# A change to a kernel

A Trainium2 kernel in raw Bass. Each change is traced through the code before it is run; then its result is given, and at the end why.

## The inputs

From the reference program:

~~~python
D_MODEL = 1024
BATCH = 1
SEQ = 512
DEPTH = 1
D_MIX = D_MODEL
D_REC = D_MIX // 2
D_ATT = D_MIX - D_REC
N_LRU_BLOCKS = 8
LRU_BLOCK = D_REC // N_LRU_BLOCKS
LRU_C = 8.0
CONV_WIDTH = 4
HEAD_DIM = 64
N_HEADS = D_ATT // HEAD_DIM
DILATED_PATTERNS = ((128, 1), (512, 4), (2048, 16))
ROPE_THETA = 10000.0
NORM_EPS = 1e-6
NEG_INF = -1e30
D_IN_PROJ = 2 * D_REC + 4 * D_ATT
SPLIT_IDX = (D_REC, 2 * D_REC, 2 * D_REC + D_ATT, 2 * D_REC + 2 * D_ATT, 2 * D_REC + 3 * D_ATT)
DEPTH_2 = 2
GRID_W = 64
CTX_LEN = 256
Q_BLOCK = 128
EPS = 1e-6
N_MOD = 6
A_HEADS = D_MODEL // 256
A_VDIM = 2 * HEAD_DIM
B_HEADS = D_MODEL // 128
B_KV_HEADS = B_HEADS // 4
B_GROUP = B_HEADS // B_KV_HEADS
A_Q = A_HEADS * 2 * HEAD_DIM
A_K = A_HEADS * 2 * HEAD_DIM
A_V = A_HEADS * A_VDIM
B_Q = B_HEADS * HEAD_DIM
B_K = B_KV_HEADS * HEAD_DIM
B_V = B_KV_HEADS * HEAD_DIM
EVEN_SPLITS = [A_Q, A_Q + A_K, A_Q + A_K + A_V, A_Q + A_K + A_V + B_Q, A_Q + A_K + A_V + B_Q + B_K]
MLA_NOPE = 64
def setup_inputs(seed=0):
    out = dict(first_inputs(seed))
    for name, value in second_inputs(seed + 1).items():
        if name != "x":
            out[name + "_2"] = value
    return out
def setup_inputs(seed=0):
    import zlib
    import numpy as np
    out = dict(_drawn_inputs(seed))
    spreads = {}
    factors = {'conv_b': 4.05,
     'b_rg_a': 8.0,
     'b_rg_x': 8.0,
     'b_ada_2': 4.578,
     'norm_mix_2': 3.808,
     'a_qk_norm_2': 6.244,
     'diff_lambda_2': 4.528,
     'a_subln_2': 2.972,
     'b_qk_norm_2': 8.0,
     'mla_q_norm_2': 8.0,
     'mla_kv_norm_2': 5.1,
     'mla_qk_norm_2': 8.0}
    for name, (base, spread) in spreads.items():
        noise = np.random.default_rng([zlib.crc32(name.encode()), seed]).standard_normal(out[name].shape)
        drawn = base * np.exp(spread * noise) if base else spread * noise
        out[name] = __import__('jax').numpy.asarray(drawn.astype(out[name].dtype))
    for name, factor in factors.items():
        out[name] = (out[name] * factor).astype(out[name].dtype)
    return out
~~~

## The kernel

This version passes the check below. Parts that the changes do not touch are left out, as marked.

~~~python
from contextlib import ExitStack
import numpy as np
import concourse.bass as bass
from concourse import mybir
ALU = mybir.AluOpType
ACT = mybir.ActivationFunctionType
F32 = mybir.dt.float32
FR = mybir.dt.float32r
I32 = mybir.dt.int32
U32 = mybir.dt.uint32
AX = mybir.AxisListType.X
D = 1024
# ... lines 13 to 18 left out
MAGIC = 12582912.0
TWO_PI = 6.283185307179586
# ... lines 21 to 27 stand in the diff
_n = 0
for _name, _k in ROWS:
    ROW_AT[_name] = _n
# ... lines 31 to 36 stand in the diff
    c = ((d >= 0) & (d <= 128)).astype(int) + ((d >= 0) & (d % 4 == 0)) + ((d >= 0) & (d % 16 == 0))
    mask = np.where(c > 0, 0.0, -1e30) + np.log(np.maximum(c, 1))
    sel = np.zeros((4, 32, 3, 128), np.float32)
    sel[:, 0, 0] = 1
    sel[:, 1, 1] = 1
    sel[:, 0, 2, 0:64] = 1
    sel[:, 1, 2, 64:96] = 1
    half = np.arange(32, dtype=np.float32) / np.float32(32)
    inv = (10000.0 ** (-half.astype(np.float64))).astype(np.float32)[None]
    def grid(dim):
# ... lines 47 to 49 left out
        row, col = (t // 64).astype(np.float32), (t % 64).astype(np.float32)
        ar, ac = (row[:, None] * f).astype(np.float64), (col[:, None] * f).astype(np.float64)
# ... lines 52 to 60 left out
        self.sems, self.n, self.found, self.bank = {}, {}, {}, {}
# ... lines 62 to 65 left out
    def up(self, name, *key, by=1):
        n = self.n[name] = self.n.get(name, 0) + by
        self.found[(name, *key)] = n
        return self.sem(name), by
# ... lines 70 to 75 left out
class Engine:
    def __init__(self, name, engine, counts):
        self.name, self.e, self.c, self.seen = name, engine, counts, {}
    def up(self, name, *key, by=1):
        return self.c.up(name, *key, by=by)
    def read(self, *label):
        return self.c.sem(f"read{self.c.bank[label][0]}"), 1
    def bank_of(self, label):
        return self.c.bank[label][0]
    def wait_ge(self, name, *key):
        if name == "read":
            b, v = self.c.bank[key]
            name = f"read{b}"
        elif name == "full":
            name = f"full{self.c.bank[key][0]}"
            v = self.c.value(name, key)
        else:
            v = self.c.value(name, key)
        if self.seen.get(name, 0) < v:
            self.e.wait_ge(self.c.sem(name), v)
            self.seen[name] = v
# ... lines 97 to 99 left out
    def fill(self, b, *label):
        n = self.n.get(b, 0)
        if n and self.e.seen.get(f"read{b}", 0) < n:
            self.e.e.wait_ge(self.c.sem(f"read{b}"), n)
            self.e.seen[f"read{b}"] = n
        self.n[b] = n + 1
        self.c.bank[label] = (b, n + 1)
        return b
    def full(self, *label):
        return self.e.up(f"full{self.c.bank[label][0]}", *label)
def program(nc, T, out, known):
    ctx = ExitStack()
    with ctx:
        C = Counts(nc, ctx, known)
        v, s, g, pe, sp = nc.vector, nc.scalar, nc.gpsimd, nc.tensor, nc.sync
        V, S, G, P, Q = (Engine("V", v, C), Engine("S", s, C), Engine("G", g, C), Engine("P", pe, C),
                         Engine("Q", sp, C))
        K = Banks(P, C)
        arena = nc.sbuf_tensor("AR", [128, 207 * 256], F32)
        AR = arena.__enter__()
        arena.__exit__(None, None, None)
        ctx.enter_context(nc.sbuf_tensor("gap0", [128, 87 * 256], F32))
        RX = ctx.enter_context(nc.sbuf_tensor("RX", [128, 3200], FR))
        RA = ctx.enter_context(nc.sbuf_tensor("RA", [128, 1664], FR))
        ctx.enter_context(nc.sbuf_tensor("gap1", [128, 40 * 256 - 4864], F32))
        RW = [ctx.enter_context(nc.sbuf_tensor(f"RW{i}", [128, 4096], FR)) for i in range(3)]
        PS = ctx.enter_context(nc.psum_tensor("PS", [128, 8, 512], F32))
        psf = PS[:].rearrange("p b n -> p (b n)")
        def bank(b):
            return PS[:, b, :]
        class Region:
            def __init__(self, kb, size):
                self.at, self.end = int(kb * 256), int((kb + size) * 256)
            def take(self, n, parts=128, dt=F32):
                a = AR[0:parts, self.at:self.at + n]
                self.at += n
                assert self.at <= self.end, (self.at, self.end)
                return a if dt == F32 else a.bitcast(dt)
        X = AR[:, 0:4096].rearrange("p (j d) -> p j d", j=4)
        CX = AR[:, 4096:6144].rearrange("p (j d) -> p j d", j=2)
        XALL = AR[:, 0:6144].rearrange("p (j d) -> p j d", j=6)
        GB = [AR[:, (24 + 4 * i) * 256:(28 + 4 * i) * 256] for i in range(4)]
        MS = Region(40, 4)
        RB0, RB1 = (AR[:, (44 + 4 * i) * 256:(48 + 4 * i) * 256] for i in range(2))
        M = Region(52, 11)
        XN0, H0, F0 = 63 * 256, 87 * 256, 111 * 256
        SLOT = [AR[:, (175 + 16 * i) * 256:(191 + 16 * i) * 256] for i in range(2)]
        SLOT += [AR[:, (111 + 16 * i) * 256:(127 + 16 * i) * 256] for i in range(2)]
        XN6 = AR[:, XN0:XN0 + 24 * 256].rearrange("p (j d) -> p j d", j=6)
        HT6 = AR[:, H0:H0 + 24 * 256].rearrange("p (c t) -> p c t", c=8)
# ... lines 150 to 156 stand in the diff
            st_at[0] += n
            assert st_at[0] <= 480
            return a
        ident, sel, mask, inv = M.take(128), M.take(384), M.take(512), M.take(32)
        gq, gm = M.take(256), M.take(192)
        rows = AR[0:NROWS, H0:H0 + 128]
        WAX = AR[:, H0 + 4096:H0 + 5120].rearrange("p (a c n) -> p a c n", a=2, c=4)
        pos_i = AR[0:4, H0 + 5120:H0 + 5248].bitcast(I32)
# ... lines 165 to 171 stand in the diff
        cosb, sinb = M.take(128).rearrange("p (j f) -> p j f", j=4), M.take(128).rearrange("p (j f) -> p j f", j=4)
        lamc = M.take(8)
        QP = [[M.take(128) for _ in range(2)] for _ in range(2)]
        wrt = M.take(128).rearrange("p (k e) -> p k e", e=16)
        IDX = M.take(16, 96, U32)
        GT = M.take(16, 96)
        MSC = M.take(104)
        nlam = lamc[:, 5:6]
        def col(name, i=0, n=None):
            a = ROW_AT[name] + i
            return COL[:, a:a + (n or 1)]
        LOADS, LOAD_AT, rr = [], {}, [0]
# ... lines 184 to 188 left out
        def cyc(key, src, shape, slots):
            add(key, src, shape, slots[rr[0] % len(slots)])
            rr[0] += 1
        def colchunk(key, w, n0, n1, slots):
            cyc(key, w[:, n0:n1].rearrange("(c p) n -> p c n", p=128), (w.shape[0] // 128, n1 - n0), slots)
        three, two = [0, 1, 2], [0, 1]
        def ada_loads(l, js, slots):
            w = T["w_ada"][0] if l < 0 else T["w_ada_2"][l]
# ... lines 197 to 214 stand in the diff
        ada_loads(-1, [2], two)
        ada_loads(0, [0, 1, 2], two)
        for i in range(2):
            colchunk(("wout", i), T["w_out"][0], i * 512, i * 512 + 512, two)
        for i, (a, b) in enumerate(EVEN_CH):
            colchunk(("even", i), T["w_in_even_2"][0], a, b, two)
# ... lines 221 to 268 left out
        def act_rstd(tag):
# ... lines 270 to 273 left out
            s.activation(y, y, ACT.Exp, scale=-0.5).then_inc(*S.up("rs_y", tag))
# ... lines 275 to 282 left out
            V.wait_ge("rs")
            v.tensor_tensor(y, y, b, ALU.mult).then_inc(*V.up("rs", tag))
# ... lines 285 to 291 stand in the diff
            if j == 2:
                return [(1, 0, 128), (2, 1, 128)] if l == 0 else [(1, 0, 128)]
# ... lines 294 to 296 left out
                e.wait_ge("full", "adab", l, j, ada_groups(l, j)[-1][0], 1)
            else:
                e.wait_ge("full", "adat", l, j)
        def sp_bias(l, j):
            n = BIAS_ROW.index((l, j))
            Mm = 1 if l < 0 else 2
# ... lines 303 to 310 left out
        def pe_ada_mm(l, j, h, b, k0=0, k1=8):
# ... lines 312 to 322 left out
        def pe_ada_end(l, j, b):
            Mm = 1 if l < 0 else 2
            P.wait_ge("d2", "x")
            P.wait_ge("read", "ada", l, j, 0)
            P.wait_ge("read", "ada", l, j, 1)
            if j in (2, 5):
                for gi, si, np_ in ada_groups(l, j):
                    for h in range(2):
                        K.fill(b, "adab", l, j, gi, h)
                        pe.matmul(bank(b)[0:np_, :], sel[:, 128 * si:128 * si + np_], RB1[:, 512 * h:512 * h + 512],
                                  start=True, stop=True).then_inc(*K.full("adab", l, j, gi, h))
# ... lines 334 to 341 stand in the diff
            if n:
                ada_row_used(V, *ADA[n - 1])
            V.wait_ge("full", "ada", l, j, h)
            src, dst = bank(V.bank_of(("ada", l, j, h))), RB1[:, 512 * h:512 * h + 512]
            if j in (2, 5):
                V.wait_ge("bias", l, j)
                v.tensor_tensor(dst, RB0[:, 512 * h:512 * h + 512], src, ALU.add).then_inc(*V.read("ada", l, j, h))
            else:
                v.tensor_copy(dst, src).then_inc(*V.read("ada", l, j, h))
        def dve_ada_end(l, j):
            Mm = 1 if l < 0 else 2
            if j in (2, 5):
                for gi, si, np_ in ada_groups(l, j):
                    for h in range(2):
                        dst = GB[gi][0:np_, 512 * h:512 * h + 512]
                        V.wait_ge("full", "adab", l, j, gi, h)
                        src = bank(V.bank_of(("adab", l, j, gi, h)))[0:np_, :]
                        if l < 0:
                            V.wait_ge("d2", "x")
                            v.tensor_tensor(dst, src, dst, ALU.mult).then_inc(*V.read("adab", l, j, gi, h))
                        else:
                            v.tensor_copy(dst, src).then_inc(*V.read("adab", l, j, gi, h))
# ... lines 364 to 367 left out
                V.wait_ge("read", "hT", "ne", 7, 0)
                V.wait_ge("read", "hT", "nc", 7, 0)
# ... lines 370 to 383 stand in the diff
                        .then_inc(*V.up("mod", l, j, m_))
        def pe_ada(l, j, b):
# ... lines 386 to 392 left out
        NORM = {"n1": (X, XN6, 4, 0, -1, (0, 1)), "nc": (CX, XN6[:, 4:6, :], 2, 4, 0, (0, 1)),
# ... lines 394 to 423 left out
        def hT_wait(e, tag, c=7):
            n = len(HTP[tag])
            e.wait_ge("read", "hT", tag, c, 0)
            if n == 2:
                e.wait_ge("read", "hT", tag, c, 1)
# ... lines 429 to 435 stand in the diff
                for pi, (j0, nj, m_) in enumerate(HTP[tag]):
                    b = K.fill(4 + n % 2, "hT", tag, c, pi)
# ... lines 438 to 444 stand in the diff
        def mod_wait(e, tag):
            l, (j0, j1) = NORM[tag][4:6]
            e.wait_ge("read", "adat", l, j0)
# ... lines 448 to 502 left out
        def pe_attn(A, fill=None):
            n = len(A.units)
            for step in range(n + 4):
                if step < n:
                    i, u = step, A.units[step]
                    p0, nk = 2 * (i % 2), u["nk"]
# ... lines 509 to 563 left out
        def act_attn(A, fill=None):
# ... lines 565 to 612 left out
        def dve_attn(A, fill=None):
# ... lines 614 to 679 left out
        def act_outproj(key, OT, scale_blk):
            for k, (c, j0, nj) in enumerate(ot_parts(OUTP[key])):
                if k % 2 == 0:
                    S.wait_ge("full", "ot", key, k)
                    src = bank(S.bank_of(("ot", key, k)))[:, 0:128 * nj]
                    dst = OT[:, c, 128 * j0:128 * (j0 + nj)]
# ... lines 686 to 689 left out
        def dve_outproj(key, OT, scale_blk, tmps, l):
            nts = OUTP[key]
            for k, (c, j0, nj) in enumerate(ot_parts(nts)):
                if k % 2:
                    V.wait_ge("full", "ot", key, k)
                    src = bank(V.bank_of(("ot", key, k)))[:, 0:128 * nj]
                    dst = OT[:, c, 128 * j0:128 * (j0 + nj)]
# ... lines 697 to 712 left out
        def pool_outproj(key, tmps):
            n = 0
            for h in range(2):
                for j in range(OUTP[key]):
                    dst = XALL[:, j, 512 * h:512 * h + 512]
# ... lines 718 to 722 left out
        def act_loads():
# ... lines 724 to 743 left out
            for i, (nm, r) in enumerate((("a_qk_norm_2", 0), ("a_qk_norm_2", 1), ("b_qk_norm_2", 0),
                                         ("b_qk_norm_2", 1))):
                s.dma_start(gq[:, 64 * i:64 * i + 64], T[nm][0, r].partition_broadcast(128))\
                    .then_inc(*S.up("d1", "x", by=16))
            s.dma_start(gm, T["mla_qk_norm_2"][0].rearrange("a b -> (a b)").partition_broadcast(128))\
                .then_inc(*S.up("d1", "x", by=16))
            s.dma_start(dlam, T["diff_lambda_2"][0].rearrange("a b -> (a b)").partition_broadcast(128))\
                .then_inc(*S.up("d1", "x", by=16))
            for j in range(2):
                s.dma_start(CX[:, j, :], T["ctx_2"][0, 128 * j:128 * j + 128, :]).then_inc(*S.up("d1", "x", by=16))
# ... lines 754 to 763 stand in the diff
            P.wait_ge("d0", "x")
            K.fill(7, "col")
            pe.transpose(bank(7)[:, 0:NROWS], rows, ident[0:NROWS, 0:NROWS]).then_inc(*K.full("col"))
# ... lines 767 to 776 stand in the diff
            s.activation(sa16, col("c_2", 0, 16), ACT.Exp, scale=-1.0).then_inc(*S.up("silu_e", "c2"))
        def dve_silu():
            V.wait_ge("full", "col")
            v.tensor_copy(COL, bank(7)[:, 0:NROWS]).then_inc(*V.read("col"))
            V.wait_ge("slz", 0)
            for key, a, src, dst, n in (("c", sa8, col("c", 0, 8), sl[:, :, 0], 8),
                                        ("c2", sa16, col("c_2", 0, 16), s16, 16)):
# ... lines 784 to 801 left out
        pcol = st(4)
# ... lines 803 to 948 left out
                    v.tensor_scalar(dst, dst, 0.5, 0.5, ALU.mult, ALU.add).then_inc(*V.up("gate", c, a))
# ... lines 950 to 1246 left out
        HEADS = {0: (8, 0, 0), 1: (8, 1, 4), 3: (8, 2, 8), 4: (2, 3, 12)}
# ... lines 1248 to 1264 left out
        def pe_even():
            nb_ = 0
            for kind, *ij in EVEN:
# ... lines 1268 to 1281 left out
                elif kind == "ht":
                    i, j = ij
                    U_ = STG[HNS.index((i, j)) % 2][1]
# ... lines 1285 to 1369 left out
        for j in range(6):
            k0, nk = (0, 768) if j < 4 else (512, 256)
# ... lines 1372 to 1379 left out
        for j in range(6):
            k0, nk = (0, 768) if j < 4 else (512, 256)
# ... lines 1382 to 1421 left out
        def dve_gsc():
            v.tensor_scalar(gsc, col("a_subln_2"), 1.0 - LAM0, None, ALU.mult).then_inc(*V.up("gsc", 0))
        OT = AR[:, F0:F0 + 6144].rearrange("p (c t) -> p c t", c=8)
# ... lines 1425 to 1429 left out
            pe_outproj("oute", O6, OT)
        norm_mem("m0")
# ... lines 1432 to 1444 stand in the diff
        vals, idxu = AR[0:48, H0 + 512:H0 + 576], AR[0:48, H0 + 576:H0 + 640].bitcast(U32)
        idxf = AR[0:48, H0 + 640:H0 + 704]
        def dims(l):
            return (6, 96, 96) if l == 0 else (4, 64, 128)
        def moe_mem(l):
# ... lines 1450 to 1458 stand in the diff
            q_ = a[:, 0:2 * nk * R].rearrange("p (k s c) -> p k s c", s=2, c=R)
            return q_[:, :, 0, :], q_[:, :, 1, :]
        def pair(i):
            return RW[i % 3][:, 0:2048], RW[i % 3][:, 2048:4096]
        def raw_half(key, hf):
            w = weight(key)
            nk = w.shape[1] // 2
# ... lines 1466 to 1557 left out
        def dve_idx(l):
# ... lines 1559 to 1565 left out
                v.tensor_copy(IDX[64:96, :], bank(6)[0:32, 32:48]).then_inc(*V.up("idx", l, 1))
                v.tensor_copy(GT[64:96, :], bank(6)[0:32, 48:64]).then_inc(*V.read("ix", l, 1))
# ... lines 1568 to 1574 stand in the diff
        def act_split(l, i):
            if i >= len(PIECES[l]):
                return
            key, hf = PIECES[l][i]
            if i < 3:
                if l:
                    S.wait_ge("used", 0, len(PIECES[0]) - 3 + i)
                S.wait_ge("full", MLAST[l], 1, OUTP[MLAST[l]] - 1)
            else:
                S.wait_ge("used", l, i - 3)
            weight_wait(S, key)
            s.copy(pair(i)[0], raw_half(key, hf)).then_inc(*S.up("hi", l, i))
        def dve_split(l, i):
            if i >= len(PIECES[l]):
                return
            key, hf = PIECES[l][i]
# ... lines 1591 to 1664 stand in the diff
                    nsp += 2
                if kind == "turn_x":
                    mod_wait(S, f"m{l}")
                    idx_wait(S, l)
                    if e:
                        S.wait_ge("xl", l, e - 1)
                    for hf in range(2):
                        b = S.bank_of(("tx", l, e, hf))
                        S.wait_ge("full", "tx", l, e, hf)
                        for k in range(4):
                            for m_, (c0, c1) in enumerate(((0, 64), (64, 96))[0:1 + (R == 96)]):
                                t = s.activation(XT[:, 4 * hf + k, c0:c1], bank(b)[:, R * k + c0:R * k + c1],
                                                 ACT.Identity, bias=MC[3][:, 4 * hf + k, m_:m_ + 1],
                                                 scale=MG[4][:, 4 * hf + k, m_:m_ + 1])
# ... lines 1679 to 1704 stand in the diff
            nsp = 0
            for nsp in range(3):
# ... lines 1707 to 1713 stand in the diff
                    nsp += 2
                if kind == "turn_x":
# ... lines 1716 to 1744 stand in the diff
            def gather(e):
                idx_wait(G, l)
                G.wait_ge("hw", l)
                if e >= 2:
                    G.wait_ge("full", "tx", l, e - 2, 1)
                g.indirect_dma_start(xs[e % 2], None, T["h_rows"],
# ... lines 1751 to 1758 stand in the diff
                g.indirect_dma_start(XDRAM[l], bass.IndirectOffsetOnAxis(ap=IDX[0:R, e:e + 1], axis=0), yo[e % 2], None,
                                     compute_op=ALU.add).then_inc(*G.up("scat", l, e, by=16))
# ... lines 1761 to 1777 stand in the diff
            act_hT(tag)
# ... lines 1779 to 1819 left out
        for i in range(2):
            o_ = F0 + 2496 + 6656 * i
# ... lines 1822 to 1833 left out
        def dve_tables_odd():
# ... lines 1835 to 1839 left out
            for i in range(2):
                gr_ = gm[:, 96 * i + 64:96 * i + 96]
                v.tensor_tensor(TM[:, i, :, 0, :], gv[:, :, 0, :], gr_.unsqueeze(1).broadcast_to([128, 4, 32]), ALU.mult)
                for q_ in range(4):
                    o_, p_ = 8 * q_, 8 * (q_ ^ 1)
# ... lines 1845 to 1921 left out
        STM = [(AR[:, o_:o_ + 512], AR[:, p_:p_ + 384], AR[:, p_ + 384:p_ + 512], AR[:, p_ + 512:p_ + 544])
               for o_, p_ in ((XN0 + 4096, XN0 + 4608), (H0 + 4608, H0 + 5120), (F0 + 15808, XN0 + 5152))]
        UP = [(j, False) for j in range(6)] + [(j, True) for j in range(4)]
# ... lines 1925 to 1934 left out
        def pe_up(gi, i):
            if 0 <= i - 3 < 10:
# ... lines 1937 to 1941 left out
                U_ = STM[(10 * gi + k) % 3][1]
# ... lines 1943 to 2221 left out
        def sync():
            for i, (key, src) in enumerate(LOADS):
                slot, no, (k, n) = LOAD_AT[key]
                if i == 1:
                    sp_loads()
                    Q.wait_ge("d0", "x")
                if key[0] == "ada" and key[3] == 1 and key[2] in (2, 5):
# ... lines 2229 to 2235 stand in the diff
                    sp.dma_start(XALL, T["x_rows"].rearrange("(j p) d -> p j d", p=128))\
                        .then_inc(*Q.up("xr", 0, by=16))
                if slot == 2 and key[0:2] in (("ada", 0), ("ada", 1)) or key[0:2] in (("gate", 0), ("up", 0)):
                    Q.wait_ge("full", "oute", 1, 5)
                if slot == 2 and key[0:3] == ("ada", 1, 5) or key[0:2] in (("gate", 1), ("up", 1)):
# ... lines 2241 to 2248 stand in the diff
        scalar()
        gpsimd()
        sync()
        return C.found
_INS = ['x', 'c', 'positions', 'w_ada', 'b_ada', 'norm_pre', 'norm_post', 'w_in', 'conv_w', 'conv_b', 'w_rg_a',
        'b_rg_a', 'w_rg_x', 'b_rg_x', 'lru_lambda', 'norm_rec', 'norm_att', 'w_out', 'c_2', 'ctx_2', 'c_ctx_2',
# ... lines 2255 to 2258 left out
    arrays, T = {}, {}
# ... lines 2260 to 2262 left out
        T[name] = nc.dram_tensor(f"in_{name}_dram", a.shape, mybir.dt.from_np(a.dtype), kind="ExternalInput").ap()
# ... lines 2264 to 2271 left out
    T, out, arrays = declare(count, inputs)
    known = program(count, T, out, None)
    nc = _bacc.Bacc("TRN2", target_bir_lowering=False, num_devices=1)
    T, out, arrays = declare(nc, inputs)
# ... lines 2276 to 2278 left out
~~~

## The check

Each version is built for the chip and then run in the instruction-level simulator with its race detector on. The run must end, and the outputs must be finite and agree with the reference within bounds. A version can fail by a data race, a semaphore race, a deadlock, NaN or inf, wrong values, a read of memory that it has not written, or a refusal by the build. The simulator fills memory that was never written with NaN and refuses most reads of bytes that still belong to an earlier tile.

## Change 1, to the kernel above

~~~diff
--- before.py
+++ after.py
@@ -21,7 +21,7 @@
 C1 = 6.28125
 C2 = float(np.float32(TWO_PI - C1) - np.float32(TWO_PI - C1) % np.float32(2.0 ** -21))
 C3 = float(TWO_PI - C1 - C2)
-ROWS = [("c", 8), ("c_2", 8), ("c_ctx_2", 8), ("norm_pre", 8), ("norm_mix_2", 16), ("norm_ffn_2", 16),
+ROWS = [("c", 8), ("c_2", 8), ("c_ctx_2", 8), ("norm_pre", 8), ("norm_mix_2", 16),
         ("conv_w", 16), ("conv_b", 4), ("b_rg_a", 4), ("b_rg_x", 4), ("lru_lambda", 4), ("norm_rec", 4),
         ("norm_att", 4), ("mla_q_norm_2", 2), ("mla_kv_norm_2", 1), ("a_subln_2", 1)]
 ROW_AT = {}
@@ -31,6 +31,8 @@
     _n += _k
 NROWS = _n
 EVEN_CH = [(0, 512), (512, 1024), (1024, 1536), (1536, 2048), (2048, 2304)]
+def perm(k):
+    return slice(512 * (k // 4) + k % 4, 512 * (k // 4) + 512, 4)
 def constants():
     ident = np.eye(128, dtype=np.float32)
     d = np.arange(128)[:, None] + 384 - np.arange(512)[None, :]
@@ -150,7 +152,8 @@
         HT4 = AR[:, H0:H0 + 16 * 256].rearrange("p (c t) -> p c t", c=8)
         stats = MS.take(480)
         sl2 = MS.take(256).rearrange("p (k m) -> p k m", m=32)
-        BCOL = MS.take(80).rearrange("p (a k) -> p a k", k=8)
+        BCOL = MS.take(48).rearrange("p (a k) -> p a k", k=8)
+        PCOL = MS.take(48).rearrange("p (k a) -> p k a", a=6)
         st_at = [0]
         def st(n):
             a = stats[:, st_at[0]:st_at[0] + n]
@@ -165,7 +168,8 @@
         pos_f = AR[0:4, H0 + 5248:H0 + 5376]
         dlam = AR[:, H0 + 5376:H0 + 5632]
         COL = M.take(NROWS)
-        brows = AR[0:80, H0 + 128:H0 + 256]
+        brows = AR[0:48, H0 + 128:H0 + 256]
+        prows = AR[0:6, F0 + 8192:F0 + 9216]
         sl = AR[:, H0 + 5632:H0 + 5888].rearrange("p (k m) -> p k m", m=32)
         MC = {j: M.take(16).rearrange("p (k m) -> p k m", m=2) for j in (0, 1, 3, 4)}
         MG = {1: M.take(16).rearrange("p (k m) -> p k m", m=2), 4: M.take(16).rearrange("p (k m) -> p k m", m=2)}
@@ -197,18 +201,17 @@
             for j in js:
                 for h in range(2):
                     colchunk(("ada", l, j, h), w, j * 1024 + h * 512, j * 1024 + h * 512 + 512, slots)
-        def down_load(l, e, h):
-            src = T["w_exp_down_2"][l, e, h * 512:h * 512 + 512, :].rearrange("(c p) n -> p c n", p=128)
-            cyc(("down", l, e, h), src, (4, 1024), three)
+        def expert_load(nm, l, e):
+            for h in range(2):
+                src = T[f"w_exp_{nm}_2"][l, e, h * 512:h * 512 + 512, :].rearrange("(p c) n -> p (c n)", c=4)
+                cyc((nm, l, e, h), src, (4, 1024), three)
         def expert_loads(l):
+            expert_load("gate", l, 0)
             for e in range(16):
-                for h in range(2):
-                    for nm in ("gate", "up"):
-                        colchunk((nm, l, e, h), T[f"w_exp_{nm}_2"][l, e], h * 512, h * 512 + 512, three)
-                    pe_, ph = (e, 0) if h else (e - 1, 1)
-                    if pe_ >= 0:
-                        down_load(l, pe_, ph)
-            down_load(l, 15, 1)
+                expert_load("up", l, e)
+                if e < 15:
+                    expert_load("gate", l, e + 1)
+                expert_load("down", l, e)
         ada_loads(-1, [0, 1], two + [2, 3])
         for i in range(6):
             colchunk(("win", i), T["w_in"][0], i * 512, i * 512 + 512, two)
@@ -285,7 +288,8 @@
         ADA = [(l, j) for l in (-1, 0, 1) for j in range(6 if l >= 0 else 3)]
         ADA_NO = {a: i for i, a in enumerate(ADA)}
         BIAS_ROW = [a for a in ADA if a[1] in (2, 5)]
-        BIAS_COL = [a for a in ADA if a[1] not in (2, 5)]
+        BIAS_COL = [a for a in ADA if a[1] in (0, 1)]
+        BIAS_PERM = [a for a in ADA if a[1] in (3, 4)]
         def ada_groups(l, j):
             if l < 0:
                 return [(0, 0, 128)]
@@ -334,8 +338,8 @@
             else:
                 K.fill(b, "adat", l, j)
                 for k in range(8):
-                    m = pe.matmul(bank(b)[:, 16 * k:16 * k + Mm], RB1[:, 128 * k:128 * k + 128],
-                                  sel[:, 0:128 * Mm:128], start=True, stop=True)
+                    m = pe.matmul(bank(b)[:, 16 * k:16 * k + Mm],
+                                  RB1[:, perm(k) if j > 2 else slice(128 * k, 128 * k + 128)], sel[:, 0:128 * Mm:128], start=True, stop=True)
                 m.then_inc(*K.full("adat", l, j))
         def dve_ada_row(l, j, h):
             n = ADA_NO[(l, j)]
@@ -370,14 +374,15 @@
             if (l, j) in ((1, 3), (1, 4)):
                 V.wait_ge("xh", 0, 15)
             V.wait_ge("read", "bcol")
+            V.wait_ge("read", "pcol")
+            bcol_ = PCOL[:, :, BIAS_PERM.index((l, j))] if j > 2 else BCOL[:, BIAS_COL.index((l, j)), :]
             V.wait_ge("full", "adat", l, j)
             v.tensor_tensor(MC[j][:, :, 0:Mm], bank(V.bank_of(("adat", l, j)))[:, 0:128]
                             .rearrange("p (k m) -> p k m", m=16)[:, :, 0:Mm],
-                            BCOL[:, BIAS_COL.index((l, j)), :].unsqueeze(2).broadcast_to([128, 8, Mm]), ALU.add)\
+                            bcol_.unsqueeze(2).broadcast_to([128, 8, Mm]), ALU.add)\
                 .then_inc(*V.read("adat", l, j))
             if j in (1, 4):
-                nm = "norm_pre" if l < 0 else ("norm_mix_2" if j == 1 else "norm_ffn_2")
-                gcol = col(nm, 0 if l < 0 else 8 * l, 8)
+                gcol = PCOL[:, :, 4 + l] if j == 4 else col("norm_pre", 0, 8) if l < 0 else col("norm_mix_2", 8 * l, 8)
                 V.wait_ge("read", "adat", l, j)
                 for m_ in range(Mm):
                     v.scalar_tensor_tensor(MG[j][:, :, m_], MC[j][:, :, m_], 1.0, gcol, ALU.add, ALU.mult)\
@@ -429,7 +434,6 @@
             elif c:
                 e.wait_ge("read", "hT", tag, c - 1, 0)
         def pe_hT(tag, behind=None):
-            j_at = NORM[tag][3]
             n = 0
             xn_wait(P, tag)
             for c in range(8):
@@ -438,7 +442,8 @@
                     n += 1
                     for j in range(nj):
                         m = pe.transpose(bank(b)[:, 128 * j:128 * j + 128],
-                                         XN6[:, j0 + j, 128 * c:128 * c + 128], ident)
+                                         XN6[:, j0 + j, perm(c) if tag in ("m0", "m1") else
+                                             slice(128 * c, 128 * c + 128)], ident)
                     m.then_inc(*K.full("hT", tag, c, pi))
                 if behind:
                     behind(c)
@@ -754,10 +759,14 @@
         sa8, sa16, s16 = st(8), st(16), st(16)
         def sp_loads():
             for l in range(-1, 2):
-                b_ = (T["b_ada"] if l < 0 else T["b_ada_2"][l:l + 1]).rearrange("a (r q) -> (a r) q", q=128)
-                for i, j in enumerate((0,) if l < 0 else (0, 3)):
-                    r0 = 16 * (2 * l + 1 + i) if l >= 0 else 0
-                    sp.dma_start(brows[r0:r0 + 16, :], b_[8 * j:8 * j + 16, :]).then_inc(*Q.up("d2", "x", by=16))
+                b_ = (T["b_ada"] if l < 0 else T["b_ada_2"][l:l + 1])
+                sp.dma_start(brows[16 * l + 16:16 * l + 32, :], b_.rearrange("a (r q) -> (a r) q", q=128)[0:16, :])\
+                    .then_inc(*Q.up("d2", "x", by=16))
+                if l >= 0:
+                    sp.dma_start(prows[2 * l:2 * l + 2, :],
+                                 b_[:, 3072:5120].rearrange("a (r q) -> (a r) q", q=1024))\
+                        .then_inc(*Q.up("d2", "x", by=16))
+            sp.dma_start(prows[4:6, :], T["norm_ffn_2"]).then_inc(*Q.up("d2", "x", by=16))
             sp.dma_start(sel, T["k_sel"]).then_inc(*Q.up("d2", "x", by=16))
             sp.dma_start(GB[0], T["norm_post"][0].partition_broadcast(128)).then_inc(*Q.up("d2", "x", by=16))
         def pe_cols():
@@ -767,10 +776,16 @@
         def pe_bcols():
             P.wait_ge("d2", "x")
             K.fill(5, "bcol")
-            pe.transpose(bank(5)[:, 0:80], brows, ident[0:80, 0:80]).then_inc(*K.full("bcol"))
+            pe.transpose(bank(5)[:, 0:48], brows, ident[0:48, 0:48]).then_inc(*K.full("bcol"))
+            K.fill(4, "pcol")
+            for k in range(8):
+                m = pe.transpose(bank(4)[:, 6 * k:6 * k + 6], prows[:, perm(k)], ident[0:6, 0:6])
+            m.then_inc(*K.full("pcol"))
         def dve_bcols():
             V.wait_ge("full", "bcol")
-            v.tensor_copy(BCOL, bank(5)[:, 0:80].rearrange("p (a k) -> p a k", k=8)).then_inc(*V.read("bcol"))
+            v.tensor_copy(BCOL, bank(5)[:, 0:48].rearrange("p (a k) -> p a k", k=8)).then_inc(*V.read("bcol"))
+            V.wait_ge("full", "pcol")
+            v.tensor_copy(PCOL, bank(4)[:, 0:48].rearrange("p (k a) -> p k a", a=6)).then_inc(*V.read("pcol"))
         def act_silu():
             S.wait_ge("read", "col")
             s.activation(sa8, col("c", 0, 8), ACT.Exp, scale=-1.0).then_inc(*S.up("silu_e", "c"))
@@ -1432,13 +1447,8 @@
         MLAST = {0: "oute", 1: "outo"}
         XDRAM = {0: T["x_rows"], 1: out.rearrange("a t d -> (a t) d")}
         def piece_list(l):
-            p = []
-            for e in range(16):
-                for h in range(2):
-                    for key in (("gate", l, e, h), ("up", l, e, h), ("down", l, e, 0) if h else ("down", l, e - 1, 1)):
-                        if key[2] >= 0:
-                            p += [(key, 0), (key, 1)]
-            return p + [(("down", l, 15, 1), 0), (("down", l, 15, 1), 1)]
+            return [(key, hf) for key, src in LOADS if key[0] in ("gate", "up", "down") and key[1] == l
+                    for hf in range(2)]
         PIECES = {l: piece_list(l) for l in range(2)}
         PIECE_AT = {l: {p: i for i, p in enumerate(PIECES[l])} for l in range(2)}
         lt, tk = AR[0:16, H0 + 768:H0 + 1536], AR[0:48, H0:H0 + 512]
@@ -1450,9 +1460,9 @@
             R = dims(l)[1]
             xs = [AR[0:R, XN0 + 1024 * i:XN0 + 1024 * i + 1024] for i in range(2)]
             yo = [AR[0:R, XN0 + 2048 + 1024 * i:XN0 + 3072 + 1024 * i] for i in range(2)]
-            ac = [AR[0:R, XN0 + 4096 + 512 * i:XN0 + 4608 + 512 * i] for i in range(2)]
+            ac = [AR[0:R, XN0 + 4096 + 1024 * i:XN0 + 5120 + 1024 * i] for i in range(2)]
             xF = [RX[:, 1600 * i:1600 * i + 16 * R + 64] for i in range(2)]
-            aF = [RA[:, 832 * i:832 * i + 8 * R + 64] for i in range(2)]
+            aF = RA[:, 0:16 * R + 64]
             XT = AR[:, H0 + 4864:H0 + 4864 + 8 * R].rearrange("p (k c) -> p k c", c=R)
             return xs, yo, ac, xF, aF, XT
         def hi_lo(a, nk, R):
@@ -1568,7 +1578,7 @@
             else:
                 xs, yo, ac, xF, aF, XT = moe_mem(l)
                 R = dims(l)[1]
-                for a, n_ in ((xF[0], 16 * R), (xF[1], 16 * R), (aF[0], 8 * R), (aF[1], 8 * R)):
+                for a, n_ in ((xF[0], 16 * R), (xF[1], 16 * R), (aF, 16 * R)):
                     v.memset(a[:, n_:n_ + 64].bitcast(F32), 0.0).then_inc(*V.up("pad", l))
         def idx_wait(e, l):
             e.wait_ge("idx", l, 1 - l)
@@ -1591,74 +1601,77 @@
             hi, lo = pair(i)
             V.wait_ge("hi", l, i)
             v.tensor_tensor(lo, raw_half(key, hf), hi.bitcast(F32), ALU.subtract).then_inc(*V.up("split", key, hf))
-        def moe_order(l):
-            o = []
+        def moe_order():
+            o = [("turn_x", 0, 0), ("gate", 0, 0), ("gate", 0, 1), ("turn_x", 1, 0)]
             for e in range(16):
-                o += [("gate", e, 0)] + ([("turn_a", e - 1, 1)] if e else []) + [("up", e, 0)]
-                if e:
-                    o += [("down", e - 1, 1)]
-                o += [("gate", e, 1), ("turn_a", e, 0), ("up", e, 1)]
-                if e + 1 < 16:
-                    o += [("turn_x", e + 1, 0)]
+                o += [("up", e, 0), ("up", e, 1)]
+                if e < 15:
+                    o += [("gate", e + 1, 0), ("turn_a", e, 0), ("gate", e + 1, 1)]
+                else:
+                    o += [("turn_a", e, 0)]
                 o += [("down", e, 0)]
-            return [("turn_x", 0, 0)] + o + [("turn_a", 15, 1), ("down", 15, 1)]
+                if e + 2 < 16:
+                    o += [("turn_x", e + 2, 0)]
+                o += [("down", e, 1)]
+            return o
         def pe_experts(l):
             nts, R, Mc = dims(l)
             xs, yo, ac, xF, aF, XT = moe_mem(l)
             nb_ = 0
-            def use(key, hf, outs, op, nk, k0, first, last):
-                i = PIECE_AT[l][(key, hf)]
-                hi, lo = [a_.rearrange("p (k n) -> p k n", k=nk) for a_ in pair(i)]
-                P.wait_ge("split", key, hf)
-                for k in range(nk):
-                    o_ = 2 * R * (k0 + k)
-                    xh, xl = op[:, o_:o_ + Mc], op[:, o_ + R:o_ + R + Mc]
-                    for n_, (st_, mv) in enumerate(((xl, hi), (xh, hi), (xh, lo))):
-                        for q_, ob in enumerate(outs):
-                            m = pe.matmul(bank(ob)[0:Mc, :], st_, mv[:, k, 512 * q_:512 * q_ + 512],
-                                          start=(first and k == 0 and n_ == 0),
-                                          stop=(last and k == nk - 1 and n_ == 2))
-                m.then_inc(*P.up("used", l, i))
-            for kind, e, h in moe_order(l):
+            def use(key, outs, op):
+                for hf in range(2):
+                    i = PIECE_AT[l][(key, hf)]
+                    k0 = 4 * key[3] + 2 * hf
+                    hi, lo = [a_.rearrange("p (k n) -> p k n", k=2) for a_ in pair(i)]
+                    P.wait_ge("split", key, hf)
+                    for k in range(2):
+                        o_ = 2 * R * (k0 + k)
+                        xh, xl = op[:, o_:o_ + Mc], op[:, o_ + R:o_ + R + Mc]
+                        for n_, (st_, mv) in enumerate(((xl, hi), (xh, hi), (xh, lo))):
+                            for q_, ob in enumerate(outs):
+                                m = pe.matmul(bank(ob)[0:Mc, :], st_, mv[:, k, 512 * q_:512 * q_ + 512],
+                                              start=(k0 + k == 0 and n_ == 0), stop=(k0 + k == 7 and n_ == 2))
+                    m.then_inc(*P.up("used", l, i))
+            for kind, e, h in moe_order():
                 if kind == "turn_x":
                     P.wait_ge(f"gath{e % 2}", l, e)
                     for hf in range(2):
                         nb_ += 1
                         b = K.fill(6 + nb_ % 2, "tx", l, e, hf)
                         for k in range(4):
-                            m = pe.transpose(bank(b)[:, R * k:R * k + R],
-                                             xs[e % 2][:, 128 * (4 * hf + k):128 * (4 * hf + k) + 128], ident[0:R, 0:R])
+                            m = pe.transpose(bank(b)[:, R * k:R * k + R], xs[e % 2][:, perm(4 * hf + k)],
+                                             ident[0:R, 0:R])
                         m.then_inc(*K.full("tx", l, e, hf))
                 elif kind == "turn_a":
-                    nb_ += 1
-                    b = K.fill(6 + nb_ % 2, "ta", l, e, h)
-                    P.wait_ge("read", "u", l, e, h)
-                    for k in range(4):
-                        m = pe.transpose(bank(b)[:, R * k:R * k + R], ac[h][:, 128 * k:128 * k + 128], ident[0:R, 0:R])
-                    m.then_inc(*K.full("ta", l, e, h))
-                elif kind == "gate":
-                    b = K.fill(2 * h, "g", l, e, h)
-                    P.wait_ge("xl", l, e)
-                    use(("gate", l, e, h), 0, [b], xF[e % 2], 4, 0, True, False)
-                    use(("gate", l, e, h), 1, [b], xF[e % 2], 4, 4, False, True)
-                elif kind == "up":
-                    b = K.fill(2 * h + 1, "u", l, e, h)
-                    use(("up", l, e, h), 0, [b], xF[e % 2], 4, 0, True, False)
-                    use(("up", l, e, h), 1, [b], xF[e % 2], 4, 4, False, True)
-                elif kind == "down":
+                    P.wait_ge("read", "up", l, e, 0)
+                    P.wait_ge("read", "up", l, e, 1)
+                    for hf in range(2):
+                        nb_ += 1
+                        b = K.fill(6 + nb_ % 2, "ta", l, e, hf)
+                        for k in range(4):
+                            m = pe.transpose(bank(b)[:, R * k:R * k + R], ac[e % 2][:, perm(4 * hf + k)],
+                                             ident[0:R, 0:R])
+                        m.then_inc(*K.full("ta", l, e, hf))
+                else:
+                    b0 = {"gate": 0, "up": 2, "down": 4}[kind]
                     if h == 0:
-                        K.fill(4, "d", l, e, 0)
-                        K.fill(5, "d", l, e, 1)
-                    P.wait_ge("read", "ta", l, e, h)
-                    use(("down", l, e, h), 0, [4, 5], aF[h], 2, 0, h == 0, False)
-                    use(("down", l, e, h), 1, [4, 5], aF[h], 2, 2, False, h == 1)
+                        for q_ in range(2):
+                            K.fill(b0 + q_, kind, l, e, q_)
+                    if kind == "down":
+                        P.wait_ge("read", "ta", l, e, 0)
+                        P.wait_ge("read", "ta", l, e, 1)
+                    else:
+                        P.wait_ge("xl", l, e)
+                    use((kind, l, e, h), [b0, b0 + 1], aF if kind == "down" else xF[e % 2])
+        def used_last(e_, l, kind, e):
+            e_.wait_ge("used", l, PIECE_AT[l][((kind, l, e, 1), 1)])
         def act_experts(l):
             nts, R, Mc = dims(l)
             xs, yo, ac, xF, aF, XT = moe_mem(l)
             nsp = 0
             for nsp in range(3):
                 act_split(l, nsp)
-            for kind, e, h in moe_order(l):
+            for kind, e, h in moe_order():
                 if kind in ("gate", "up", "down"):
                     act_split(l, nsp + 1)
                     act_split(l, nsp + 2)
@@ -1679,26 +1692,27 @@
                         t.then_inc(*S.read("tx", l, e, hf))
                     hi, lo = hi_lo(xF[e % 2], 8, R)
                     if e >= 2:
-                        S.wait_ge("used", l, PIECE_AT[l][(("up", l, e - 2, 1), 1)])
+                        used_last(S, l, "up", e - 2)
                     elif l:
-                        S.wait_ge("used", 0, PIECE_AT[0][(("up", 0, 14 + e, 1), 1)])
+                        used_last(S, 0, "up", 14 + e)
                     S.wait_ge("read", "tx", l, e, 0)
                     S.wait_ge("read", "tx", l, e, 1)
                     s.copy(hi, XT).then_inc(*S.up("xh", l, e))
-                if kind == "gate":
-                    S.wait_ge("used", l, PIECE_AT[l][(("gate", l, e, h), 1)])
+                if kind == "gate" and h == 1:
+                    used_last(S, l, "gate", e)
+                    if e >= 2:
+                        S.wait_ge("full", "ta", l, e - 2, 1)
+                    s.activation(ac[e % 2], psf[0:R, 0:1024], ACT.Tanh, scale=0.5).then_inc(*S.up("th", l, e))
+                if kind == "turn_a":
+                    hi, lo = hi_lo(aF, 8, R)
                     if e:
-                        S.wait_ge("full", "ta", l, e - 1, h)
-                    s.activation(ac[h], bank(2 * h)[0:R, :], ACT.Tanh, scale=0.5).then_inc(*S.up("th", l, e, h))
-                if kind == "turn_a":
-                    hi, lo = hi_lo(aF[h], 4, R)
-                    if e:
-                        S.wait_ge("used", l, PIECE_AT[l][(("down", l, e - 1, h), 1)])
+                        used_last(S, l, "down", e - 1)
                     elif l:
-                        S.wait_ge("used", 0, PIECE_AT[0][(("down", 0, 15, h), 1)])
-                    S.wait_ge("full", "ta", l, e, h)
-                    s.copy(hi, bank(S.bank_of(("ta", l, e, h)))[:, 0:4 * R].rearrange("p (k c) -> p k c", c=R))\
-                        .then_inc(*S.up("ah", l, e, h))
+                        used_last(S, 0, "down", 15)
+                    for hf in range(2):
+                        S.wait_ge("full", "ta", l, e, hf)
+                        s.copy(hi[:, 4 * hf:4 * hf + 4, :], bank(S.bank_of(("ta", l, e, hf)))[:, 0:4 * R]
+                               .rearrange("p (k c) -> p k c", c=R)).then_inc(*S.up("ah", l, e, hf))
         def dve_experts(l):
             nts, R, Mc = dims(l)
             xs, yo, ac, xF, aF, XT = moe_mem(l)
@@ -1707,7 +1721,7 @@
                 dve_split(l, nsp)
             if l:
                 V.wait_ge("pad", l)
-            for kind, e, h in moe_order(l):
+            for kind, e, h in moe_order():
                 if kind in ("gate", "up", "down"):
                     dve_split(l, nsp + 1)
                     dve_split(l, nsp + 2)
@@ -1716,29 +1730,37 @@
                     hi, lo = hi_lo(xF[e % 2], 8, R)
                     V.wait_ge("xh", l, e)
                     v.tensor_tensor(lo, XT, hi.bitcast(F32), ALU.subtract).then_inc(*V.up("xl", l, e))
-                if kind == "gate":
-                    V.wait_ge("th", l, e, h)
-                    v.scalar_tensor_tensor(ac[h], ac[h], 1.0, bank(2 * h)[0:R, :], ALU.add, ALU.mult)\
-                        .then_inc(*V.read("g", l, e, h))
-                if kind == "up":
-                    V.wait_ge("used", l, PIECE_AT[l][(("up", l, e, h), 1)])
-                    V.wait_ge("read", "g", l, e, h)
-                    v.scalar_tensor_tensor(ac[h], ac[h], 0.5, bank(2 * h + 1)[0:R, :], ALU.mult, ALU.mult)\
-                        .then_inc(*V.read("u", l, e, h))
+                if kind == "gate" and h == 1:
+                    V.wait_ge("th", l, e)
+                    v.scalar_tensor_tensor(ac[e % 2][:, 0:512], ac[e % 2][:, 0:512], 1.0, bank(0)[0:R, :], ALU.add,
+                                           ALU.mult).then_inc(*V.read("gate", l, e, 0))
+                    v.scalar_tensor_tensor(ac[e % 2][:, 512:1024], ac[e % 2][:, 512:1024], 1.0, bank(1)[0:R, :], ALU.add,
+                                           ALU.mult).then_inc(*V.read("gate", l, e, 1))
+                if kind == "up" and h == 1:
+                    used_last(V, l, "up", e)
+                    V.wait_ge("read", "gate", l, e, 0)
+                    V.wait_ge("read", "gate", l, e, 1)
+                    v.scalar_tensor_tensor(ac[e % 2][:, 0:512], ac[e % 2][:, 0:512], 0.5, bank(2)[0:R, :], ALU.mult,
+                                           ALU.mult).then_inc(*V.read("up", l, e, 0))
+                    v.scalar_tensor_tensor(ac[e % 2][:, 512:1024], ac[e % 2][:, 512:1024], 0.5, bank(3)[0:R, :],
+                                           ALU.mult, ALU.mult).then_inc(*V.read("up", l, e, 1))
                 if kind == "turn_a":
-                    hi, lo = hi_lo(aF[h], 4, R)
-                    V.wait_ge("ah", l, e, h)
-                    v.tensor_tensor(lo, bank(V.bank_of(("ta", l, e, h)))[:, 0:4 * R].rearrange("p (k c) -> p k c", c=R),
-                                    hi.bitcast(F32), ALU.subtract).then_inc(*V.read("ta", l, e, h))
+                    hi, lo = hi_lo(aF, 8, R)
+                    for hf in range(2):
+                        V.wait_ge("ah", l, e, hf)
+                        v.tensor_tensor(lo[:, 4 * hf:4 * hf + 4, :], bank(V.bank_of(("ta", l, e, hf)))[:, 0:4 * R]
+                                        .rearrange("p (k c) -> p k c", c=R),
+                                        hi[:, 4 * hf:4 * hf + 4, :].bitcast(F32), ALU.subtract)\
+                            .then_inc(*V.read("ta", l, e, hf))
                 if kind == "down" and h == 1:
-                    V.wait_ge("used", l, PIECE_AT[l][(("down", l, e, 1), 1)])
+                    used_last(V, l, "down", e)
                     V.wait_ge("read", "adab", l, 5, 3, 1)
                     if e >= 2:
                         V.wait_ge("scat", l, e - 2)
                     for hf in range(2):
                         v.scalar_tensor_tensor(yo[e % 2][:, 512 * hf:512 * hf + 512], bank(4 + hf)[0:R, :],
                                                GT[0:R, e:e + 1], GB[3][0:R, 512 * hf:512 * hf + 512], ALU.mult,
-                                               ALU.mult).then_inc(*V.read("d", l, e, hf))
+                                               ALU.mult).then_inc(*V.read("down", l, e, hf))
         def pool_experts(l):
             nts, R, Mc = dims(l)
             xs, yo, ac, xF, aF, XT = moe_mem(l)
@@ -1751,8 +1773,8 @@
                                      bass.IndirectOffsetOnAxis(ap=IDX[0:R, e:e + 1], axis=0))\
                     .then_inc(*G.up(f"gath{e % 2}", l, e, by=16))
             def scatter(e):
-                G.wait_ge("read", "d", l, e, 0)
-                G.wait_ge("read", "d", l, e, 1)
+                G.wait_ge("read", "down", l, e, 0)
+                G.wait_ge("read", "down", l, e, 1)
                 G.wait_ge("xw", l)
                 if e:
                     G.wait_ge("scat", l, e - 1)
@@ -1761,17 +1783,15 @@
             gather(0)
             gather(1)
             for e in range(16):
-                if e:
-                    scatter(e - 1)
-                if 1 <= e + 1 < 15:
+                if e < 14:
                     gather(e + 2)
-            scatter(15)
+                scatter(e)
         def act_moe(l):
             tag = f"m{l}"
             if l:
                 S.wait_ge("full", "route", 0, 0)
                 S.wait_ge("full", "route", 0, 1)
-            s.dma_start(wrt, T["w_router_2"][l].rearrange("(k p) e -> p k e", p=128)).then_inc(*S.up("rt", l, by=16))
+            s.dma_start(wrt.rearrange("p (h c) e -> p h (c e)", h=2), T["w_router_2"][l].rearrange("(h p c) e -> p h (c e)", h=2, c=4)).then_inc(*S.up("rt", l, by=16))
             res_wait(S, MLAST[l])
             S.wait_ge("full", "ot", MLAST[l], len(ot_parts(OUTP[MLAST[l]])) - 1)
             act_norm(tag)
@@ -2229,7 +2249,7 @@
                     sp_bias(key[1], key[2])
                 if key == ("ada", 1, 0, 1):
                     sp_moe(0)
-                if key == ("up", 1, 0, 0):
+                if key == ("gate", 1, 0, 1):
                     sp_moe(1)
                 if key == ("ada", 1, 2, 1):
                     Q.wait_ge("scat", 0, 15)
@@ -2241,8 +2261,8 @@
                     Q.wait_ge("full", "outo", 1, 3)
                 if no:
                     slot_freed(Q, slot, users[slot][no - 1])
-                sp.dma_start(SLOT[slot][:, 0:k * n].rearrange("p (c n) -> p c n", c=k) if k > 1 else SLOT[slot][:, 0:n],
-                             src).then_inc(*Q.up(f"w{slot}", key, by=16))
+                dst = SLOT[slot][:, 0:k * n]
+                sp.dma_start(dst if len(src.shape) == 2 else dst.rearrange("p (c n) -> p c n", c=k), src).then_inc(*Q.up(f"w{slot}", key, by=16))
             Q.wait_ge("scat", 1, 15)
         tensor()
         vector()
~~~

### Trace

1. The diff, hunk by hunk:
   - `ROWS` loses `norm_ffn_2`, and `perm(k)` is new.
   - `BCOL` shrinks to 48 columns and `PCOL` (48) is new. `brows` has 48 rows, and `prows` is new at F0+8192.
   - Expert loads become row halves of shape (4, 1024) in a new order.
   - Biases for j = 3, 4 go through `BIAS_PERM` and `PCOL`. The `adat` matmuls, m0/m1 transposes, `turn_x`, `turn_a` and `wrt` become permuted.
   - `sp_loads` and `pe_bcols`/`dve_bcols` fill `prows` and use bank 4.
   - `piece_list` follows `LOADS`. `ac` becomes two 1024-wide buffers and `aF` one buffer.
   - `moe_order`, `use`, the expert bodies and the Pool order change, with banks 0/1 gate, 2/3 up, 4/5 down, 6/7 turns.
   - The `sp_moe(1)` trigger moves, and the SP destination shape rule changes.

2. Row tables. `NROWS` falls from 108 to 92, so `COL` shrinks. `MS` shows 480+256+48+48 = 832 of 1024 columns, 16 more than before; growth is small. `BIAS_COL` is (-1,0),(-1,1),(0,0),(0,1),(1,0),(1,1). `brows[16*l+16:16*l+32]` gives rows 0, 16, 32, each holding j=0 then j=1 in eights, which matches `a*8+k`.

3. Does `PCOL` index the right row? `b_[:, 3072:5120]` splits into q=1024 rows j=3 and j=4 at 2l and 2l+1. `BIAS_PERM` is (0,3),(0,4),(1,3),(1,4), the same order. `prows[4:6]` holds `norm_ffn_2`, read at `4 + l`. Bank 4 column 6k+a matches `p (k a) -> p k a`, a=6. All indices agree.

4. Who orders `prows` and bank 4? The new DMAs count on `d2`, and PE waits for its total. `K.fill(4, "pcol")` is matched by one `V.read("pcol")`, and `V.wait_ge("read", "pcol")` precedes the use. In columns, `prows` is 36608 to 37632. `SLOT[3]` ends at 143*256 = 36608, so the ada loads do not touch it. It lies on RW1 (36608 to 40704), whose printed use is in the expert phase, long after the `mod` chain that waits on `pcol`. Other early users of that area are in left-out lines.

5. Permutation. `perm(5)` is slice(513, 1024, 4): 128 columns, 513 to 1021. Chunk k=4h+c holds feature 512h+4p+c. The weight source `(p c) n -> p (c n)` of half h puts row 512h+4p+c at partition p, block c. `use` takes k0 = 4h+2hf and block 2hf+k, the same c. The router source `(h p c) e` agrees. `MC[3]`, `MC[4]` and `MG[4]` come from the permuted `RB1` slice plus `PCOL`, so `act_hT` and `turn_x` scaling use matching features. The gathered `h_rows` are row data, permuted only at `turn_x`. `ac[e % 2][:, perm(...)]` matches the row order of down. Numerically consistent.

6. Is a strided stationary or transpose operand legal? The step is within a partition and starts are multiples of 4 bytes, which meets the element alignment rule of the Trainium skill's SBUF page.

7. Piece order. `LOADS` gives gate 0, then for each e up e, gate e+1, down e, each h0 then h1. `moe_order` gives gate 0; up 0; gate 1 h0, turn_a 0, gate 1 h1; down 0 h0, turn_x 2, down 0 h1; at e=15 up, turn_a, down. Same weight order. With 96 steps there are 192 pieces. At step s ACT splits 2s+3 and 2s+4, waiting on used 2s and 2s+1. PE step s+1 needs 2s+2 (already split) and 2s+3 (needs only used 2s). No cycle.

8. Groups. `start` is true only at k0+k==0, n_==0, once in each of the two banks; `stop` is at chunk 7. Each output is 512 fp32, one bank. The fill is done at h==0 only and paired with reads ("gate"/"up"/"down", q_) for q 0 and 1. No second group opens in a bank before the first is read.

9. Single `aF`. Turn_a 1 writes it after `used_last(S, l, "down", 0)`, and PE has down 0 before up 1. DVE writes lo after `ah`, and PE down waits on both `ta` reads. For l=1, Mc=128, R=64, the last slice ends at 14*64+64+128 = 1088 = 16R+64, covered by the pad. For R=96 the view is 1600 of 1664. Fits.

10. `xF` and `XT`. Turn_x 2 stands after down(0,0) and waits for the last piece of up 0, which is the last reader of `xF[0]`. `XT` reuse waits `xl` of e-1. For l=1, e=0 and 1 wait on up 14 and up 15. In `turn_x` 15 the reader to clear is up 13, already waited.

11. `ac`. Could tanh for e=2 overwrite data that `turn_a` 0 still reads? `S.wait_ge("full", "ta", l, e - 2, 1)` closes it. `ac[1]` now ends at XN0+6144 = H0, touching no neighbour. The old rows at XN tile 5 are read by the h_rows write; gather waits `hw`, tx waits the gather, and tanh follows gate, so the write has finished.

12. Bank sharing of ACT and DVE. Tanh reads `psf[0:R, 0:1024]`, banks 0 and 1, after gate's last piece. DVE waits `th` before either bank, and PE's gate e+1 fill waits the DVE reads. Banks 2/3 are read only by DVE after `used_last`. In banks 6/7, ACT copies, `ah` fires, then DVE reads and increments. The collision that the Trainium skill's PSUM page describes for two engines on one bank × quadrant is not reached. That page's advanced companion allows one instruction to read several PSUM banks.

13. Pool order. Queue: gather 0, gather 1, gather 2, scatter 0, gather 3, scatter 1. Gather 3 sits behind scatter 0, which needs down 0. PE reaches turn_x 3 only inside down 1, so down 0 is finished. At e=13 gather 15 precedes scatter 13, and turn_x 15 follows down(13,0): gather 15 needs scatter 12 and tx 13, both earlier. Each `gath` semaphore has one gather in flight; `scat` is chained by e-1.

14. Yo. DVE at down e waits scat e-2, which needs only down e-2 reads and the Pool queue. No cycle. `sp_moe(1)` triggers on `("gate", 1, 0, 1)`, the second expert load of l=1, the position that `("up", 1, 0, 0)` held.

15. SP shapes. Expert sources are [128, 4096] with a flat slot of the same shape. A one-chunk 3-D source now gets a 3-D destination with c=1, also equal. `raw_half` gets nk=2, 2048 columns, the pair half size.

16. Weighing. No printed line yields a race, cycle, bad index or wrong value. The riskiest new access is the single `aF` rewritten each expert; `used_last(S, l, "down", e - 1)` closes it. What remains open is unseen early use of the `prows` columns. The forecast is a pass.

Verdict before the run: it passes the check (chance of passing: 84 in 100).

### Result

The version passed the check. It also gave the right result on a Trainium2 chip.

## Why change 1 passed

A near version failed with a data race:

~~~text
RaceCondition: Single-core race (core 0)
READ(RA) without proper synchronization with prior op WRITE(RA) which is Activation instruction #1741, but this READ is only synchronized with Activation instructions through #1740.
Prior Instruction I-19863 : ACT TensorCopy wait:S[s_full6]>=227 out=[dt.float32r@RA_set+512:[[1664, 128], [128, 4], [1, 64]]] in=[dt.float32@PS_set+3072:[[4096, 128], [1, 256]]]  update:S[s_ah]++1
[cut]
~~~

From that version to this one:

~~~diff
--- before.py
+++ after.py
@@ -1659,5 +1659,6 @@
                             K.fill(b0 + q_, kind, l, e, q_)
                     if kind == "down":
-                        P.wait_ge("read", "ta", l, e, h)
+                        P.wait_ge("read", "ta", l, e, 0)
+                        P.wait_ge("read", "ta", l, e, 1)
                     else:
                         P.wait_ge("xl", l, e)
~~~

The place most easily broken is the first half of `down` in layer 1. There `R` is 64 but `Mc` is 128, so each stationary slice is twice as wide as its data. For chunk 3, `o_` = 2·64·3 = 384. The slice `xl = op[:, o_ + R:o_ + R + Mc]` covers columns 448 to 575, and columns 512 to 575 are the hi part of chunk 4. `turn_a` writes that part in its second copy, `hf` = 1.

The near version waited only for `P.wait_ge("read", "ta", l, e, h)`, so `down` h=0 waited for half 0 alone. Its message names the ACT write at `RA_set+512`, pattern `[[1664, 128], [128, 4], [1, 64]]`, with `s_ah` incremented: exactly chunks 4 to 7. The READ(RA) was ordered only through Activation #1740, not #1741. The printed part of the message does not name the reading instruction; it is likely the chunk 3 `xl` matmul.

The passing line `P.wait_ge("read", "ta", l, e, 1)` covers that write, because DVE increments this read only after `ah` for `hf` = 1. In layer 0 both `R` and `Mc` are 96, and no slice overhangs. The rule comes from the code and the message: order every byte a read covers, including columns whose output rows are discarded.

The trace in hindsight. The forecast was right. Step 9 decided it: "PE down waits on both `ta` reads". It checked the overhang only at the last slice, 896+64+128 = 1088, where the pad takes it. It never saw chunk 3 reaching into chunk 4, so the wait looked like bookkeeping. Step 16 named another `aF` line, `used_last`, as the one that closes the riskiest access.

Step 14 is false in "which needs only down e-2 reads and the Pool queue": `scatter` also has `G.wait_ge("xw", l)` and, when its own expert is not 0, a wait on the previous `scat`. No cycle follows.

The doubt about early use of the `prows` columns, which step 4 left to unprinted lines, is settled by the pass for this program.

To carry over. When separate padded operand buffers are merged into one, and the matmul slice is wider than the data (`Mc` over `R`), check the overhang of the slice at each wait boundary inside the buffer, not only at its end.
